# Gate projection of the GLA mixer moved from an fp32 matmul to a split float32r matmul with K = 98, with new operand buffers and reordered waits

A Trainium2 kernel in raw Bass, reviewed for correctness before it was run.

## The reference

~~~python
import math
import jax, jax.numpy as jnp
from jax import lax
import numpy as np
D_MODEL = 2048
BATCH = 1
SEQ = 512
DEPTH = 1
DEC_BATCH = 8
DEC_SEQ = 4
PAST_LEN = 4096
PAGE_SIZE = 128
D_MIX = D_MODEL
D_GLA = D_MIX // 2
GLA_HEADS = 4
GLA_DK = D_GLA // 2 // GLA_HEADS
GLA_DV = D_GLA // GLA_HEADS
GLA_RANK = 16
GLA_TAU = 16.0
GLA_CHUNK = 64
D_CONV = D_MIX // 4
CONV_W = 3
D_CM = D_MIX // 4
CM_HEADS = 4
CM_HD = D_CM // CM_HEADS
CM_CHUNK = 128
D_FF = ((8 * D_MODEL + 3 * 256 - 1) // (3 * 256)) * 256
EPS = 1e-6
IN_SIZES = (GLA_HEADS * GLA_DK, GLA_HEADS * GLA_DK, D_GLA, D_GLA, GLA_RANK,
            D_CONV, D_CONV, D_CONV, D_CM, D_CM)
D_IN = sum(IN_SIZES)
kernel_name = "hybrid_gla_shortconv_chunkmlp_step"
def _split_idx():
    idx, acc = [], 0
    for s in IN_SIZES[:-1]:
        acc += s
        idx.append(acc)
    return idx
def rmsnorm(x, g):
    xf = x.astype(jnp.float32)
    y = xf * lax.rsqrt(jnp.mean(xf * xf, axis=-1, keepdims=True) + EPS)
    return (y * g.astype(jnp.float32)).astype(x.dtype)
def layernorm(x, g, b):
    xf = x.astype(jnp.float32)
    mu = jnp.mean(xf, axis=-1, keepdims=True)
    xc = xf - mu
    y = xc * lax.rsqrt(jnp.mean(xc * xc, axis=-1, keepdims=True) + EPS)
    return (y * g.astype(jnp.float32) + b.astype(jnp.float32)).astype(x.dtype)
def gla_chunked(q, k, v, loga, S0):
    B, L = q.shape[0], q.shape[1]
    C = math.gcd(L, GLA_CHUNK)
    N = L // C
    def blk(t):
        return t.reshape(B, N, C, GLA_HEADS, t.shape[-1]).transpose(0, 3, 1, 2, 4).astype(jnp.float32)
    qb, kb, vb, ab = blk(q), blk(k), blk(v), blk(loga)
    b = jnp.cumsum(ab, axis=3)
    g = b[:, :, :, -1]
    qt = qb * jnp.exp(b)
    kt = kb * jnp.exp(-b)
    kd = kb * jnp.exp(g[:, :, :, None] - b)
    mask = jnp.tril(jnp.ones((C, C), dtype=bool))
    A = jnp.where(mask, jnp.einsum('bhncd,bhnsd->bhncs', qt, kt), 0.0)
    o_intra = jnp.einsum('bhncs,bhnse->bhnce', A, vb)
    dS = jnp.einsum('bhncd,bhnce->bhnde', kd, vb)
    def step(S, inp):
        g_n, dS_n = inp
        return jnp.exp(g_n)[..., None] * S + dS_n, S
    S_fin, S_prev = lax.scan(step, S0.astype(jnp.float32),
                             (jnp.moveaxis(g, 2, 0), jnp.moveaxis(dS, 2, 0)))
    S_prev = jnp.moveaxis(S_prev, 0, 2)
    o = o_intra + jnp.einsum('bhncd,bhnde->bhnce', qt, S_prev)
    o = o.transpose(0, 2, 3, 1, 4).reshape(B, L, GLA_HEADS, GLA_DV)
    return o, S_fin.astype(S0.dtype)
def mixer(xn, S0, conv_buf, w_in, w_a2, b_a, gla_g, conv_w, conv_b, cm_ln_g, cm_ln_b, cm_ws, cm_bs, w_out):
    B, L, _ = xn.shape
    proj = xn @ w_in
    q, k, v, r, a_lr, cb, cc, ch, cu, cv = jnp.split(proj, _split_idx(), axis=-1)
    loga = jax.nn.log_sigmoid((a_lr @ w_a2 + b_a).astype(jnp.float32)) / GLA_TAU
    o, S_new = gla_chunked((q * (GLA_DK ** -0.5)).reshape(B, L, GLA_HEADS, GLA_DK),
                           k.reshape(B, L, GLA_HEADS, GLA_DK),
                           v.reshape(B, L, GLA_HEADS, GLA_DV),
                           loga.reshape(B, L, GLA_HEADS, GLA_DK), S0)
    o = o * lax.rsqrt(jnp.mean(o * o, axis=-1, keepdims=True) + EPS)
    o = o * gla_g.reshape(GLA_HEADS, GLA_DV).astype(jnp.float32)
    o_gla = o.reshape(B, L, D_GLA).astype(xn.dtype) * jax.nn.silu(r)
    z = cc * ch
    zp = jnp.concatenate([conv_buf.astype(z.dtype), z], axis=1)
    conv = conv_b
    for j in range(CONV_W):
        conv = conv + conv_w[j] * zp[:, j:j + L]
    o_conv = cb * conv
    conv_new = zp[:, L:]
    u = jax.nn.gelu(cu, approximate=False)
    vv = layernorm(jax.nn.gelu(cv, approximate=False), cm_ln_g, cm_ln_b)
    T = min(L, CM_CHUNK)
    N = L // T
    vb = vv.reshape(B, N, T, CM_HEADS, CM_HD)
    Wm = jnp.where(jnp.tril(jnp.ones((T, T), dtype=bool)), cm_ws[:, :T, :T], 0.0)
    zc = jnp.einsum('hts,bnshc->bnthc', Wm, vb) + jnp.transpose(cm_bs[:, :T])[None, None, :, :, None]
    o_cm = u * zc.reshape(B, L, D_CM)
    out = jnp.concatenate([o_gla, o_conv, o_cm], axis=-1) @ w_out
    return out, S_new, conv_new, vv
def swiglu(x, w_gate, w_up, w_down):
    return (jax.nn.silu(x @ w_gate) * (x @ w_up)) @ w_down
def setup_inputs(seed: int = 0) -> dict:
    key = jax.random.key(seed)
    ks = jax.random.split(key, 24)
    nrm = lambda k, s: jax.random.normal(k, s, dtype=jnp.float32)
    return {
        "x_prompt": nrm(ks[0], (BATCH, SEQ, D_MODEL)),
        "x_sample": nrm(ks[1], (DEC_BATCH, DEC_SEQ, D_MODEL)),
        "state_gla": nrm(ks[2], (DEPTH, DEC_BATCH, GLA_HEADS, GLA_DK, GLA_DV)),
        "state_conv": nrm(ks[3], (DEPTH, DEC_BATCH, CONV_W - 1, D_CONV)),
        "norm1_g": 1.0 + 0.05 * nrm(ks[4], (DEPTH, D_MODEL)),
        "w_in": nrm(ks[5], (DEPTH, D_MODEL, D_IN)) * D_MODEL ** -0.5,
        "w_a2": nrm(ks[6], (DEPTH, GLA_RANK, GLA_HEADS * GLA_DK)) * GLA_RANK ** -0.5,
        "b_a": 0.1 * nrm(ks[7], (DEPTH, GLA_HEADS * GLA_DK)),
        "gla_g": 1.0 + 0.05 * nrm(ks[8], (DEPTH, D_GLA)),
        "conv_w": nrm(ks[9], (DEPTH, CONV_W, D_CONV)) * CONV_W ** -0.5,
        "conv_b": 0.01 * nrm(ks[10], (DEPTH, D_CONV)),
        "cm_ln_g": 1.0 + 0.05 * nrm(ks[11], (DEPTH, D_CM)),
        "cm_ln_b": 0.01 * nrm(ks[12], (DEPTH, D_CM)),
        "cm_ws": 0.1 * nrm(ks[13], (DEPTH, CM_HEADS, CM_CHUNK, CM_CHUNK)),
        "cm_bs": 1.0 + 0.1 * nrm(ks[14], (DEPTH, CM_HEADS, CM_CHUNK)),
        "w_out": nrm(ks[15], (DEPTH, D_MIX, D_MODEL)) * D_MIX ** -0.5,
        "norm2_g": 1.0 + 0.05 * nrm(ks[16], (DEPTH, D_MODEL)),
        "w_gate": nrm(ks[17], (DEPTH, D_MODEL, D_FF)) * D_MODEL ** -0.5,
        "w_up": nrm(ks[18], (DEPTH, D_MODEL, D_FF)) * D_MODEL ** -0.5,
        "w_down": nrm(ks[19], (DEPTH, D_FF, D_MODEL)) * D_FF ** -0.5,
        "final_g": 1.0 + 0.05 * nrm(ks[20], (D_MODEL,)),
    }
def reference(x_prompt, x_sample, state_gla, state_conv, norm1_g, w_in, w_a2, b_a, gla_g, conv_w, conv_b,
              cm_ln_g, cm_ln_b, cm_ws, cm_bs, w_out, norm2_g, w_gate, w_up, w_down, final_g):
    xp, xs = x_prompt, x_sample
    S0p = jnp.zeros((BATCH, GLA_HEADS, GLA_DK, GLA_DV), dtype=x_prompt.dtype)
    cbp = jnp.zeros((BATCH, CONV_W - 1, D_CONV), dtype=x_prompt.dtype)
    gla_p, conv_p, gla_s, conv_s, cmv_s = [], [], [], [], []
    for l in range(DEPTH):
        lw = (w_in[l], w_a2[l], b_a[l], gla_g[l], conv_w[l], conv_b[l], cm_ln_g[l], cm_ln_b[l],
              cm_ws[l], cm_bs[l], w_out[l])
        hp, Sp, cp, _ = mixer(rmsnorm(xp, norm1_g[l]), S0p, cbp, *lw)
        xp = xp + hp
        xp = xp + swiglu(rmsnorm(xp, norm2_g[l]), w_gate[l], w_up[l], w_down[l])
        hs, Ss, cs, vs = mixer(rmsnorm(xs, norm1_g[l]), state_gla[l], state_conv[l], *lw)
        xs = xs + hs
        xs = xs + swiglu(rmsnorm(xs, norm2_g[l]), w_gate[l], w_up[l], w_down[l])
        gla_p.append(Sp); conv_p.append(cp)
        gla_s.append(Ss); conv_s.append(cs); cmv_s.append(vs)
    y_prompt = rmsnorm(xp, final_g)
    y_sample = rmsnorm(xs, final_g)
    return (y_prompt, y_sample, jnp.stack(gla_p), jnp.stack(conv_p), jnp.stack(gla_s), jnp.stack(conv_s), jnp.stack(cmv_s))
_drawn_inputs = setup_inputs
def setup_inputs(seed=0):
    import zlib
    import numpy as np
    out = dict(_drawn_inputs(seed))
    spreads = {}
    factors = {'gla_g': 3.239, 'conv_b': 8.0, 'cm_ln_b': 5.759, 'cm_bs': 3.194, 'norm2_g': 2.826}
    for name, (base, spread) in spreads.items():
        noise = np.random.default_rng([zlib.crc32(name.encode()), seed]).standard_normal(out[name].shape)
        drawn = base * np.exp(spread * noise) if base else spread * noise
        out[name] = __import__('jax').numpy.asarray(drawn.astype(out[name].dtype))
    for name, factor in factors.items():
        out[name] = (out[name] * factor).astype(out[name].dtype)
    return out
~~~

## The kernel before

This version passed the check below.

Parts that the change does not touch are left out, as marked.

~~~python
from contextlib import ExitStack
import concourse.bass as bass
from concourse import mybir
F32 = mybir.dt.float32
F32R = mybir.dt.float32r
I32 = mybir.dt.int32
ALU = mybir.AluOpType
ACT = mybir.ActivationFunctionType
P = 128
D = 2048
KT = D // P
TP = 512
DB, DS = 8, 4
TS = DB * DS
T = TP + TS
QB = P + DS
TH = T // 2
HEADS, DK, DV, RANK = 4, 128, 256, 16
CHUNK = 64
NCHUNK = TP // CHUNK
PAIRS = NCHUNK // 2
DFF = 5632
FT = DFF // P
EPS = 1e-6
T_Q, T_CV, T_CONV, T_CU, T_R, N_IN = 1, 17, 21, 33, 37, 45
HK = KT // 2
CH = HK * P
RING = 4
SHIFT = 4
BACKWARD = (2, 5)
RAW = 2
NP = 7
NQ = 6
HQ = 6
Q_ORDER = (0, 1, 2, 3, 4, None, 5, 6)
NPQ = len(Q_ORDER)
C_Q = 10
C_T = C_Q + NPQ * NQ
C_OUT = C_T + 2 * (N_IN - T_CV)
MIX_SINGLE_AT = C_OUT - 6
HP = HK // 2
PAIRS_H = (3, 3, 4, 4, 4, 4)
PAIR_AT = tuple(sum(PAIRS_H[:c]) for c in range(len(PAIRS_H)))
NCH = len(PAIRS_H)
BATCHES = KT // 4
C_B = C_OUT + NP * BATCHES
C_ST = C_B + KT
NS = FT + NCH * BATCHES
HID_FORM = (0, 3, 6, 1, 4, 2, 5)
TAIL = NS - BATCHES
C11, C22, C12, C21 = range(4)
PARTS = ((0, 1), (1, 1), (0, 0), (1, 0))
LAST_ORDER = (0, 1, 2, 5, 4, 3, 6)
T_OF = (0, 3, 1, 2)
T_LAST = HK - 1
MIX_ORDER = list(range(HK, KT)) + list(range(HK))
GROUPS = ((0, 2), (2, 4), (4, 6))
VAR1_AT = 8
VT_AT = tuple(C_T + i for i in range(3))
Z_AT = (C_T + 3, C_T + 6)
B_AT = tuple(C_T + 8 + 2 * i for i in range(5))
KDT_AT = C_T + 18
QS_AT = tuple(C_T + 20 + i for i in range(8))
MU_AT, VAR_CM_AT, VVT_AT, ZC_AT = C_T + 19, C_T + 21, C_T + 28, (C_T + 30, C_T + 32)
S_AT = (C_T + 25, C_T + 29, C_T + 32) + tuple(C_T + 33 + 2 * i for i in range(7))
P_AT = tuple(C_T + 34 + 2 * i for i in range(4))
OSQ_AT = C_T + 40
ON_AT = tuple(C_T + 42 + 2 * i for i in range(4))
BLOCKS = tuple((a * TH + at, skip, w) for a in range(2)
               for at, skip, w in ((0, 0, P), (P, 0, P), (TH - P, 3 * P - TH, TH - 2 * P)))
WARM = 18
NV_OUT = 12
SPLIT_AT = {1: 2, 3: 3, 10: 4, 15: 5}
V_G1, V_G2, V_GF, V_GLA, V_CW, V_CB, V_LG, V_LB, NV = 0, 16, 32, 48, 56, 68, 72, 76, 80
A_KINDS = ("var1", "vt", "z", "b", "mu", "var_cm", "vvt", "p", "s", "on")
V_KINDS = A_KINDS + ("kdt", "zc", "qs")
# ... lines 77 to 93 left out
def build(nc, xT, w_alr, w_in, w_kv, w_kc, w_oa, w_out, w_gu, w_d4, w_d3, vecs, wa2, wm, wsbd, bs, s0, cbuf, ident, tri, maskA, maskS,
          bmask, yT, gla_p, gla_s, conv_o, cmv):
    with ExitStack() as ctx:
        def sb(name, shape, dt=F32):
            return ctx.enter_context(nc.sbuf_tensor(name, shape, dt))
        def sem(name):
            return ctx.enter_context(nc.semaphore(name))
# ... lines 101 to 110 left out
        with nc.sbuf_tensor("y_first", [P, 4, HK, TH], F32) as y_first:
# ... lines 112 to 114 left out
        with ExitStack() as late:
            late.enter_context(nc.sbuf_tensor("trunk_head", [P, 9, T], F32))
            hf_hi = late.enter_context(nc.sbuf_tensor("hf_hi", [P, NP, TH], F32R))
            hf_lo = late.enter_context(nc.sbuf_tensor("hf_lo", [P, NP, TH], F32R))
        trunk = sb("trunk", [P, KT, T])
        with nc.sbuf_tensor("y_second", [P, 4, HK, TH], F32) as y_second:
            pass
        with ExitStack() as late:
            sg_hi = late.enter_context(nc.sbuf_tensor("sg_hi", [P, 3, HK, TH], F32R))
            sg_lo = late.enter_context(nc.sbuf_tensor("sg_lo", [P, 3, HK, TH], F32R))
            hst = late.enter_context(nc.sbuf_tensor("hst", [P, 4, T], F32))
            w_22 = late.enter_context(nc.sbuf_tensor("w_22", [P, CH], F32))
            w_12 = late.enter_context(nc.sbuf_tensor("w_12", [P, CH], F32))
            w_s = late.enter_context(nc.sbuf_tensor("w_s", [P, CH], F32))
        with ExitStack() as late:
            th = late.enter_context(nc.sbuf_tensor("th", [P, 4, HQ, TH], F32R))
            tl = late.enter_context(nc.sbuf_tensor("tl", [P, 4, HQ, TH], F32R))
            alr_b = late.enter_context(nc.sbuf_tensor("alr_b", [P, T], F32))
            kv_22 = late.enter_context(nc.sbuf_tensor("kv_22", [P, HQ * P], F32))
            kv_12 = late.enter_context(nc.sbuf_tensor("kv_12", [P, HQ * P], F32))
            kv_s = late.enter_context(nc.sbuf_tensor("kv_s", [P, HQ * P], F32))
            kv_c = late.enter_context(nc.sbuf_tensor("kv_c", [P, CH], F32))
        with ExitStack() as states:
            s0_hi = states.enter_context(nc.sbuf_tensor("s0_hi", [P, 2, 4 * DV], F32R))
            s0_lo = states.enter_context(nc.sbuf_tensor("s0_lo", [P, 2, 4 * DV], F32R))
        with ExitStack() as late:
            late.enter_context(nc.sbuf_tensor("mix_head", [P, KT, T], F32))
            fa_hi = late.enter_context(nc.sbuf_tensor("fa_hi", [P, 3, HP, TH], F32R))
            fa_lo = late.enter_context(nc.sbuf_tensor("fa_lo", [P, 3, HP, TH], F32R))
        mix = sb("mix", [P, KT, T])
        kd = sb("kd", [P, 4, HEADS * DK])
        ov = sb("ov", [3 * TS, HEADS * DV])
        qm = sb("qm", [P, DB * QB + TS], F32R)
        vs4 = qm[:, 0:HEADS * DV]
        kd4 = sb("kd4", [P, HEADS * DK], F32R)
        S = sb("S", [P, HEADS, DV])
        with nc.sbuf_tensor("alw", [P, KT, P], F32R) as alw:
            pass
        S0 = sb("S0", [P, 2, 4 * DV])
        with nc.sbuf_tensor("lnb", [P, T], F32) as lnb:
            pass
        kdm = sb("kdm", [P, 4, DK], F32R)
        ovm = sb("ovm", [3 * TS, HEADS * TS])
        triu = sb("triu", [P, P + TS])
        mA = sb("mA", [P, HEADS * CHUNK], I32)
        mS = sb("mS", [3 * TS, HEADS * TS], I32)
        bm = sb("bm", [P, DB])
        egp = sb("egp", [P, NCHUNK, HEADS])
        egs = sb("egs", [P, HEADS, DB])
        wsb = sb("wsb", [32, 4, TS])
        zp = sb("zp", [P, 2 + TP + DB * (2 + DS)])
        cbs = sb("cbs", [P, 4, 2 * DB])
        o_tok, vs, ATs = ov[0:2 * TS], ov[2 * TS:], ovm[2 * TS:]
# ... lines 168 to 170 left out
        AT = kT
        v = trf[:, 2 * HEADS * T:2 * HEADS * T + 4 * HEADS * DV].rearrange("p (f j e) -> p f j e", f=8, j=4)
        mxf = mix[:].rearrange("p k t -> p (k t)")
        loga = mxf[:, 0:5 * 512].rearrange("p (j d) -> p j d", j=5)
        ex_g, ex_p, ex_n = (mxf[:, (5 + i) * 512:(6 + i) * 512] for i in range(3))
        vvts = mix[0:TS, 4, 0:TP]
        vvt = mix[:, 0:4, 0:TP]
        cmq = mix[:, 10:12, :]
        wmm = S[:].rearrange("p h e -> p (h e)")[:, 0:512]
        bsb = S[:].rearrange("p h e -> p (h e)")[:, 512:1024]
        kdf = kd[:].rearrange("p j d -> p (j d)")
        alr = alr_b[0:2 * RANK + 1, :]
        wa2s = kdf[0:2 * RANK + 1, T:T + HEADS * DK]
        q_first = zp[:, 2:2 + T]
        osq = kdf[:, 0:2 * T].rearrange("p (a t) -> p a t", a=2)
        orstd = kdf[:, 2 * T:3 * T]
        colf = vec[:, V_G1:V_G1 + len(BLOCKS)]
        diag = tmp[:].rearrange("p a t -> p (a t)")[:, 0:len(BLOCKS) * P]
        al_raw = tmp[:].rearrange("p a t -> p (a t)")[:, 0:KT * RANK]
        acc = [ctx.enter_context(nc.psum_tensor(f"acc{i}", [P, 2, 512], F32)) for i in range(2)]
        g01 = ctx.enter_context(nc.psum_tensor("g01", [P, 2, 512], F32))
        g23 = ctx.enter_context(nc.psum_tensor("g23", [P, 2, 512], F32))
        g = [g01[:, 0, :], g01[:, 1, :], g23[:, 0, :], g23[:, 1, :]]
        w_11, w_21 = w_raw[:, 0, :], w_raw[:, 1, :]
        pa, pb, pc, pd = acc[1], acc[0], g01, g23
        opf_hi, opf_lo = (o[:].rearrange("p k t -> p (k t)").rearrange("p (f k t) -> p f k t", f=4, k=HK)
                          for o in (op_hi, op_lo))
# ... lines 198 to 214 left out
        h_dram = nc.dram_tensor("h_dram", (P, KT, T), F32).ap()
        hf_dram = [nc.dram_tensor(f"hf_dram{i}", (NP, P, FT // 2, TH), F32).ap() for i in range(2)]
# ... lines 217 to 328 left out
        plan, order = mixer_plan()
        def number(piece):
            return order.index(piece) + 1
        def parts(kinds, piece):
# ... lines 333 to 358 left out
        def block_a(idx):
            return (w_11, w_s[:], w_s[:], w_12[:], w_11, w_s[:], w_22[:])[idx]
        def rows(b):
            return trunk[:, 4 * b:4 * b + 4, :].rearrange("p (q r) (t c) -> p q r t c", r=2, t=2)
        def pairs_of(s):
# ... lines 364 to 382 left out
        def _(sp):
# ... lines 384 to 400 left out
            for dst, src in ((idn[:], ident), (triu[:], tri), (mA[:], maskA), (mS[2 * TS:], maskS), (bm[:], bmask),
                             (wsb[:], wsbd), (cbs[:], cbuf)):
                sp.dma_start(dst, src).then_inc(mid_in, 16)
            def load_mix_block(s, j):
                if s == 0:
# ... lines 406 to 454 left out
            load_kv_block(0, 4)
            for s in range(1, NQ):
                for j in (1, 3, 0, 4, 2):
                    load_kv_block(s, j)
            for c in range(C_T, C_OUT):
                if c == C_T + 6:
                    sp.wait_ge(chunk_done, C_T)
                    sp.dma_start(wa2s, wa2).then_inc(wa_in, 16)
                if c == C_T + 10:
                    load_s0(0)
                    load_s0(1)
                if c == C_T + 14:
                    sp.wait_ge(inter, number(("z", 1)))
                    sp.dma_start(wmm, wm).then_inc(wm_in, 16)
                    sp.dma_start(bsb, bs.partition_broadcast(P)).then_inc(wm_in, 16)
                for i in range(8):
                    if c == QS_AT[i] + 5:
                        load_s0((i + 2) % 8, (i + 2) // 8)
                    if c == S_AT[2 + i] + 7:
# ... lines 474 to 600 left out
            sp.wait_ge(s0_out[1], 16 * 4)
        @block.gpsimd
        def _(pool):
            nc.gpsimd.memset(one[:], 0.0).then_inc(zeroed, 1)
            pool.wait_ge(zeroed, 1)
            nc.gpsimd.memset(onesf[:], 1.0).then_inc(zeroed, 1)
            pool.wait_ge(zeroed, 2)
            nc.gpsimd.memset(alw[:].bitcast(F32), 0.0).then_inc(zeroed, 1)
            pool.wait_ge(zeroed, 3)
            nc.gpsimd.memset(alr[2 * RANK:2 * RANK + 1, :], 1.0).then_inc(zeroed, 1)
            pool.wait_ge(zeroed, 4)
            nc.gpsimd.memset(zp[:, 0:2], 0.0).then_inc(zeroed, 1)
            pool.wait_ge(zeroed, 5)
            pool.wait_ge(mid_in, 16 * 7)
            pool.wait_ge(wm_in, 16 * 2)
            w3 = wmm.rearrange("p (h t) -> p h t", h=4)
            nc.gpsimd.affine_select(out=w3, in_=w3, compare_op=ALU.is_ge, fill=0.0, base=0,
                                    pattern=[[0, 4], [1, P]], channel_multiplier=-1).then_inc(zeroed, 1)
            pool.wait_ge(zeroed, 6)
            nc.gpsimd.affine_select(out=wsb[:], in_=wsb[:], compare_op=ALU.is_ge, fill=0.0, base=0,
                                    pattern=[[0, 4], [1, TS]], channel_multiplier=-1).then_inc(zeroed, 1)
            for i, a in enumerate((1, 0)):
                pool.wait_ge(factor_copy, i + 1)
                pool.wait_ge(y_scaled, 12 + 8 * i)
                for k in range(NV_OUT, KT, 2):
                    y = trunk[:, k:k + 2, a * TH:(a + 1) * TH]
                    nc.gpsimd.tensor_tensor(y_out[a][k // HP][:, k % HP:k % HP + 2, :], y, rstd[:, a * TH:(a + 1) * TH].unsqueeze(1).to_broadcast([P, 2, TH]),
                                            ALU.mult).then_inc(out_p, 1)
        @block.scalar
        def _(act):
            own, took = Count(), Count()
            def chain(ins):
                ins.then_inc(a_own, 1)
                act.wait_ge(a_own, own.up())
            def load_tables(function):
                chain(nc.scalar.activation(one[:], one[:], function))
            def take():
                act.wait_ge(v_to_a, took.up())
            def split_hi(c, slot):
# ... lines 640 to 642 left out
                nc.scalar.copy(w_hi[:, slot % RING, :], w_raw[:, slot % RAW, :]).then_inc(hi_ready, 1)
            act.wait_ge(zeroed, 1)
            load_tables(ACT.Sqrt)
            act.wait_ge(consts_in, 16)
            act.wait_ge(alr_w_in, 16)
            act.wait_ge(zeroed, 3)
            nc.scalar.copy(alw[:, :, 0:RANK], al_raw.rearrange("p (k m) -> p k m", k=KT)).then_inc(alr_hi, 1)
            for k in range(KT):
                act.wait_ge(x_in[k // 2], 16)
# ... lines 652 to 656 left out
                elif k in SPLIT_AT:
                    split_hi(SPLIT_AT[k], SPLIT_AT[k])
            def early(out, src):
                nc.scalar.copy(two(out), src).then_inc(acc_free, 1)
            def t_hi_kv(i):
# ... lines 662 to 665 left out
            for k in range(KT):
                if k >= 2:
                    act.wait_ge(sq_add, k - 1)
                nc.scalar.activation(tmp[:, k % 2, :], trunk[:, k, :], ACT.Square).then_inc(sq_done, 1)
                if k < 2 * HQ:
                    act.wait_ge(op_rdy, k + 1)
                    nc.scalar.mul(trunk[:, k, :], trunk[:, k, :], vec[:, V_G1 + k:V_G1 + k + 1]).then_inc(x_scaled, 1)
                if k == HK:
                    split_hi(6, 6)
                    act.wait_ge(chunk_done, 4)
                    early(alr[0:2 * RANK, :], g23[0:2 * RANK, :, 0:TH])
                    early(q_first, accv(1))
                if k in (9, 12):
                    split_hi(4 + k // 3, 4 + k // 3)
                if k == 13:
                    act.wait_ge(chunk_done, 6)
                    act.wait_ge(kvt_rdy, 1)
                    early(qT[:, 1, :], accv(2))
                if k in (7, 11):
                    t_hi_kv(k // 4 - 1)
            def split_s0_hi(i):
                act.wait_ge(s0_in[i % 2], 16 * (i // 2 + 1))
                if i >= 2:
                    act.wait_ge(inter, number(("qs", i - 2)))
                if i == 0:
                    act.wait_ge(inter, number(("kdt", 0)))
                nc.scalar.copy(s0_hi[:, i % 2, :], S0[:, i % 2, :]).then_inc(s0_split_h, 1)
            def gate_tile(i, function):
# ... lines 694 to 698 left out
            def post(kind, i):
                act.wait_ge(inter, number((kind, i)))
                last = None
                if kind == "var1":
                    last = nc.scalar.activation(two(rstd[:]), g01[:, :, 0:TH], ACT.Sqrt, bias=EPS, scale=1.0 / D)
                elif kind == "vt":
                    if i:
                        last = nc.scalar.copy(v[:, 4 * i - 2:4 * i, :, :], g23[:].rearrange("p a (j e) -> p a j e", j=4))
                elif kind == "z":
                    js = range(4) if i == 0 else (4,)
# ... lines 709 to 766 left out
            def mix_single_hi():
                act.wait_ge(mix_done, 8)
                act.wait_ge(post_v, parts(V_KINDS, order[-1]))
                act.wait_ge(inter, number(order[-1]))
                act.wait_ge(stored, 16)
                for i in range(2):
# ... lines 773 to 1064 left out
            def copy_factor(a, bank, n):
                act.wait_ge(factor_psum, n)
                nc.scalar.copy(rstd[:, a * TH:(a + 1) * TH], bank[:, 1, 0:TH]).then_inc(factor_copy, 1)
            for idx in range(3):
                block_hi(NS - 1, idx)
# ... lines 1070 to 1098 left out
        def _(pe):
# ... lines 1100 to 1107 left out
            def chunk(c, slot, t, par, ks, start, stop, rhs_hi=op_hi, rhs_lo=op_lo, ready=None):
# ... lines 1109 to 1116 left out
                last.then_inc(chunk_done, 1)
            pe.wait_ge(zeroed, 2)
            for _ in range(WARM):
                nc.tensor.matmul(g01[:, 0, 0:P], onesf[:], onesf[:], start=True, stop=True)
# ... lines 1121 to 1147 left out
            def kd_transposes(i):
                w = P if i < 4 else TS
                for h in range(HEADS):
                    last = nc.tensor.transpose(g[1][0:w, h * P:(h + 1) * P], ex_g[:, h * w:(h + 1) * w], idn[:])
                return last
            def scores(i):
                for h in range(HEADS):
                    for r in (0, CHUNK):
                        tok = slice(i * P + r, i * P + r + CHUNK)
                        nc.tensor.matmul(g[2][r:r + CHUNK, h * P + r:h * P + r + CHUNK], kT[:, h, tok],
                                         qT[:, h, tok], start=True, stop=True)
                    nc.tensor.matmul(g[2][0:CHUNK, h * P + CHUNK:(h + 1) * P], ex_p[:, h * P:h * P + CHUNK],
                                     qT[:, h, i * P + CHUNK:(i + 1) * P], start=True, stop=True)
            def piece(kind, i):
                n = number((kind, i))
                before = order[:n - 1]
                if kind == "qs":
                    before = order[:number(("qs", i - 1 - i % 2) if i > 1 else ("kdt", 0))]
                elif kind == "s" and i >= 2:
                    before = order[:max(number(p) for p in before if p[0] in ("s", "p") or p == ("zc", 0))]
                elif kind == "on" and i:
                    before = order[:number(("on", i - 1))]
                elif kind == "var_cm":
                    before = order[:number(("mu", 0))]
                elif (kind, i) == ("s", 0):
                    before = order[:number(("var_cm", 0))]
                if (kind, i) == ("zc", 0):
                    pe.wait_ge(post_v, parts(V_KINDS, ("vvt", 0)))
                elif any(p[0] in V_KINDS for p in before):
                    pe.wait_ge(post_v, sum(p[0] in V_KINDS for p in before))
                if any(p[0] in A_KINDS for p in before):
                    pe.wait_ge(post_a, sum(p[0] in A_KINDS for p in before))
                if kind == "var1":
                    pe.wait_ge(zeroed, 5)
                    pe.wait_ge(sq_add, KT)
                    last = ones_product(g01, rstd[:])
                elif kind == "z":
                    pe.wait_ge(mid_in, 16 * 7)
                    pe.wait_ge(wa_in, 16)
                    for j in (range(4) if i == 0 else (4,)):
                        rows = P if j < 4 else TS
                        last = nc.tensor.matmul(g[j % 4][0:rows, :], alr[:, j * P:j * P + rows], wa2s,
                                                start=True, stop=True)
                elif kind == "b":
                    if i >= 1:
                        kd_transposes(i - 1)
                        scores(i - 1)
                    w, tr = (P, triu[:, 0:P]) if i < 4 else (TS, triu[0:TS, P:P + TS])
                    for h in range(HEADS):
                        last = nc.tensor.matmul(g[0][:, h * w:(h + 1) * w], loga[0:w, i, h * P:(h + 1) * P], tr,
                                                start=True, stop=True)
                elif kind == "kdt":
                    last = kd_transposes(4)
                elif kind == "mu":
                    pe.wait_ge(cm_sum, 3)
                    last = ones_product(g23, lnb[:])
                elif kind == "var_cm":
                    last = ones_product(g23, lnb[:])
                elif kind == "vvt":
                    for j in range(4):
                        for h in range(4):
                            last = nc.tensor.transpose(g[j][:, h * P:(h + 1) * P],
                                                       mix[:, 12 + h, j * P:(j + 1) * P], idn[:])
                elif kind == "zc":
                    if i == 0:
                        pe.wait_ge(zeroed, 7)
                        for h in range(4):
                            nc.tensor.transpose(g[0][0:TS, h * P:(h + 1) * P], mix[:, 12 + h, TP:T], idn[:])
                    for h in (range(3) if i == 0 else (3,)):
                        for j in range(4):
                            last = nc.tensor.matmul(g[(h + 1) % 4][:, j * P:(j + 1) * P], vvt[:, j, h * P:(h + 1) * P],
                                                    wmm[:, h * P:(h + 1) * P], start=True, stop=True)
                    if i == 1:
                        for h in range(4):
                            last = nc.tensor.matmul(g[1][:, h * TS:(h + 1) * TS], vvts[:, h * P:(h + 1) * P],
                                                    wsb[:, h, :], start=True, stop=True)
                elif kind == "vt":
                    if i == 0:
                        pe.wait_ge(kv_read, 4 * NQ)
                        pe.wait_ge(kv_out, NQ)
                        for f in range(8):
                            last = nc.tensor.transpose(g[f // 4][0:TS, (f % 4) * P:(f % 4 + 1) * P],
                                                       trunk[:, 8 + f, TP:T], idn[:])
                    else:
                        for f in range(4):
                            for j in range(4):
                                last = nc.tensor.transpose(g[f][:, j * P:(j + 1) * P],
                                                           trunk[:, 4 + 4 * i + f, j * P:(j + 1) * P], idn[:])
                elif kind == "p":
                    tok = slice(P * i, P * (i + 1))
                    for h in range(HEADS):
                        for e in range(2):
# ... lines 1240 to 1275 left out
                elif kind == "on":
                    pe.wait_ge(osq_rdy, i + 1)
                    last = ones_product(g01, osq[:, 0, :])
                last.then_inc(inter, 1)
            banks = (pa, pc, pb, pa, pb, pc, pd)
            def tile_half(c):
# ... lines 1282 to 1521 left out
        def _(dve):
            own, took = Count(), Count()
            def chain(ins):
                ins.then_inc(v_own, 1)
                dve.wait_ge(v_own, own.up())
# ... lines 1527 to 1540 left out
            nc.vector.tensor_tensor(alw[:, :, RANK:2 * RANK], al_raw.rearrange("p (k m) -> p k m", k=KT),
                                    f32(alw[:, :, 0:RANK]), ALU.subtract).then_inc(alr_w, 1)
            for k in range(KT):
                op_lo_scaled(k, k + 1, V_G1 + k)
# ... lines 1545 to 1568 left out
            for k in range(KT):
                dve.wait_ge(sq_done, k + 1)
                if k == 0:
                    nc.vector.tensor_copy(rstd[:], tmp[:, 0, :]).then_inc(sq_add, 1)
                else:
                    dve.wait_ge(sq_add, k)
                    nc.vector.tensor_tensor(rstd[:], rstd[:], tmp[:, k % 2, :], ALU.add).then_inc(sq_add, 1)
                if k == HK:
                    split_lo(6, 6)
# ... lines 1578 to 1588 left out
            t_made_kv(2)
            def normalised(out, src, rows=P):
                nc.vector.tensor_tensor(out, src[0:rows, :, 0:TH], two(rstd[0:rows, :]), ALU.mult)\
                    .then_inc(acc_free, 1)
# ... lines 1593 to 1614 left out
            def query_blocks(h):
                q = qT[:, h, TP:T].rearrange("p (b t) -> p b t", b=DB)
                hi, lo = (qm[:, n:n + DB * QB].rearrange("p (b c) -> p b c", b=DB)[:, :, 0:DS] for n in (0, TS))
                chain(nc.vector.tensor_copy(hi, q))
                return nc.vector.tensor_tensor(lo, q, f32(hi), ALU.subtract)
            def split_s0_lo(i):
                if i == 0:
                    chain(nc.vector.memset(f32(qm[:]), 0.0))
                    query_blocks(0)
                dve.wait_ge(s0_split_h, i + 1)
# ... lines 1625 to 1633 left out
                dve.wait_ge(osq_a, 2 * h + 2)
                nc.vector.tensor_tensor(osq[:, 0, :], osq[:, 0, :], osq[:, 1, :], ALU.add).then_inc(osq_rdy, 1)
            def post(kind, i):
                dve.wait_ge(inter, number((kind, i)))
                last = None
                if kind == "var1":
                    dve.wait_ge(post_a, parts(A_KINDS, (kind, i)))
                    chain(nc.vector.reciprocal(rstd[:], rstd[:]))
                    dve.wait_ge(acc_free, 1)
                    last = nc.vector.tensor_tensor(alr[0:2 * RANK, :], alr[0:2 * RANK, :], rstd[0:2 * RANK, :], ALU.mult)
                elif kind == "z":
                    for j in (range(4) if i == 0 else (4,)):
                        rows = P if j < 4 else TS
                        if j < 3:
                            take()
                        else:
                            dve.wait_ge(post_a, parts(A_KINDS, (kind, i)))
                        last = nc.vector.scalar_tensor_tensor(out=loga[0:rows, j, :], in0=g[j % 4][0:rows, :],
                                                              scalar=0.0, in1=loga[0:rows, j, :],
                                                              op0=ALU.min, op1=ALU.subtract)
                elif kind == "b":
                    w = P if i < 4 else TS
                    n, lc = (2, CHUNK) if i < 4 else (DB, DS)
                    tok = slice(i * P, i * P + w)
                    if i >= 1:
                        kd_out(i - 1)
                        scores_out(i - 1)
                    take()
                    take()
                    chain(nc.vector.tensor_copy(ex_g[:, 0:4 * w], g[0][:, 0:4 * w]))
                    b4 = g[0][:, 0:4 * w].rearrange("p (a l) -> p a l", l=lc)
                    x4 = ex_g[:, 0:4 * w].rearrange("p (a l) -> p a l", l=lc)
# ... lines 1666 to 1705 left out
                elif kind == "var_cm":
                    dve.wait_ge(post_a, parts(A_KINDS, (kind, i)))
                    chain(nc.vector.reciprocal(lnb[:], lnb[:]))
                    for h in range(4):
                        last = nc.vector.scalar_tensor_tensor(out=mix[:, 12 + h, :], in0=mix[:, 12 + h, :],
                                                              scalar=vec[:, V_LG + h:V_LG + h + 1], in1=lnb[:],
                                                              op0=ALU.mult, op1=ALU.mult)
                    chain(last)
                    for h in range(4):
                        last = nc.vector.tensor_scalar(mix[:, 12 + h, :], mix[:, 12 + h, :],
# ... lines 1716 to 1727 left out
                            bsb[:, h * P:(h + 1) * P].unsqueeze(1).to_broadcast([P, 4, P]), ALU.add)
                    if i == 1:
                        dve.wait_ge(cmv_out, 16)
                        for h in range(4):
                            last = nc.vector.tensor_tensor(
                                mix[:, 12 + h, TP:T].rearrange("p (b t) -> p b t", b=DB),
                                g[1][:, h * TS:(h + 1) * TS].rearrange("p (b t) -> p b t", b=DB),
                                bsb[:, h * P:h * P + DS].unsqueeze(1).to_broadcast([P, DB, DS]), ALU.add)
                elif kind == "vt":
                    if i == 0:
                        last = nc.vector.tensor_copy(vs.rearrange("t (a e) -> t a e", a=2), g01[0:TS])
                    else:
                        last = nc.vector.tensor_copy(v[:, 4 * i - 4:4 * i - 2, :, :],
                                                     g01[:].rearrange("p a (j e) -> p a j e", j=4))
                elif kind == "p":
                    for h in range(HEADS):
                        ds = g[2 + h // 2][:, (h % 2) * DV:(h % 2 + 1) * DV]
                        if i == 0:
                            last = nc.vector.tensor_copy(S[:, h, :], ds)
# ... lines 1747 to 1755 left out
                elif kind == "s":
                    if i == 0:
                        for r in (0, TS):
                            nc.vector.tensor_copy(ovm[r:r + TS, :].rearrange("s (h t) -> s h t", h=HEADS),
                                                  idn[r:r + TS, r:r + TS].unsqueeze(1).to_broadcast([TS, HEADS, TS]))
                        chain(nc.vector.memset(ATs, 0.0))
                        last = nc.vector.copy_predicated(ATs, mS[2 * TS:], g[2][2 * TS:3 * TS, 0:HEADS * TS])
                    elif i == 1:
# ... lines 1764 to 1881 left out
            def kv_outputs(s, piece):
                q, y = s % 2, kv[:, s]
                dve.wait_ge(chunk_done, done_q(NPQ * s + (5, 5, 6, 7)[piece]))
                if piece == C11:
                    nc.vector.tensor_tensor(y[:, 0, 0:TH], pa[:, q, 0:TH], rstd[:, 0:TH], ALU.mult).then_inc(kv_read, 1)
                elif piece == C22:
                    dve.wait_ge(p5_kv, s + 1)
# ... lines 1889 to 1897 left out
                else:
                    nc.vector.tensor_tensor(y[:, 1, 0:TH], pd[:, q, 0:TH], rstd[:, 0:TH], ALU.mult).then_inc(kv_read, 1)
            def mix_block_lo(s, idx):
                n = NP * s + idx
# ... lines 1902 to 2042 left out
            def add_square(n):
                before = n + 1 if n < KT else n + 2
                dve.wait_ge(hsq_done, n + 1)
                dve.wait_ge(hsq_add, before)
                nc.vector.tensor_tensor(rstd[:], rstd[:], tmp[:, n % 2, :], ALU.add).then_inc(hsq_add, 1)
            def differences(b, made, at):
                nc.vector.tensor_tensor(b[:, 0:2, :], b[:, 1::2, :], b[:, 0:2, :], ALU.subtract).then_inc(made, 1)
# ... lines 2050 to 2180 left out
            dve.wait_ge(acc_free, N_IN)
            nc.vector.memset(rstd[:], 0.0).then_inc(hsq_add, 1)
            dve.wait_ge(x_back, 16 * 4)
            dve.wait_ge(stored, 16)
# ... lines 2185 to 2292 left out
            for s in range(2, NS):
                for idx in range(NP):
# ... lines 2295 to 2326 left out
                    if s == FT + 2 and idx == NP - 1:
                        nc.vector.memset(rstd[:], 0.0).then_inc(hsq_add, 1)
            def add_part(i):
                half = rstd[:, PARTS[i][1] * TH:(PARTS[i][1] + 1) * TH]
# ... lines 2331 to 2366 left out
INS = ("xT", "w_alr", "w_in", "w_kv", "w_kc", "w_oa", "w_out", "w_gu", "w_d4", "w_d3", "vecs", "wa2", "wm", "wsbd", "bs", "s0", "cbuf",
       "ident", "tri", "maskA", "maskS", "bmask")
OUTS = (("yT", (P, 2, KT, TH)), ("gla_p", (HEADS, DK, DV)), ("gla_s", (HEADS, 2, P, 4 * DV)),
        ("conv_o", (P, 4, 2 + 2 * DB)), ("cmv", (P, 4, TS)))
def kernel(**inputs):
# ... lines 2372 to 2395 left out
    wkc = kv[kq:].reshape(KT - 2 * HQ, P, NQ, 2, P).transpose(2, 1, 3, 0, 4).reshape(NQ, P, CH)
    wkv = blocks(kv[:kq])[np.arange(4 * NQ).reshape(NQ, 4)[:, [0, 2, 3, 1]].reshape(-1)]
    gu = np.stack([a["w_gate"][0].reshape(D, FT, P), a["w_up"][0].reshape(D, FT, P)], axis=2).reshape(D, 2 * DFF)
    wgu = blocks(gu)[np.arange(4 * FT).reshape(FT, 4)[:, [0, 2, 3, 1]].reshape(-1)]
    wd = a["w_down"][0].reshape(FT // 2, 2, P, BATCHES, 2, 2, P)
    def down_blocks(part):
        y = np.stack([part[:, k, :, :, :, r, :] for r, k in ((0, 0), (1, 0), (1, 1), (0, 1))])
        return y.transpose(3, 0, 2, 4, 1, 5).reshape(4 * BATCHES, P, -1)
    cols = [feature_major(a[n].reshape(-1, size))[:, :, j] for n, size in
            (("norm1_g", D), ("norm2_g", D), ("final_g", D), ("gla_g", HEADS * DV), ("conv_w", 512), ("conv_b", 512),
             ("cm_ln_g", 512), ("cm_ln_b", 512)) for j in range(a[n].size // size)]
    ws = a["cm_ws"][0]
    wsbd = np.zeros((TS, 4, TS), ws.dtype)
    for b in range(DB):
        wsbd[b * DS:(b + 1) * DS, :, b * DS:(b + 1) * DS] = ws[:, :DS, :DS].transpose(2, 0, 1)
    s, t = np.arange(P)[:, None], np.arange(P)[None, :]
    tri = ((s <= t) & (s // CHUNK == t // CHUNK)) / 16.0
    tri_s = ((s <= t) & (s // DS == t // DS))[:, :TS] / 16.0
    arrays = {
        "xT": feature_major(x),
        "w_alr": wal.reshape(KT, P, RANK).transpose(1, 0, 2),
        "w_in": win,
        "w_kv": wkv,
        "w_kc": wkc,
        "w_oa": down_blocks(wo[:D // 2].reshape(HP, 2, P, BATCHES, 2, 2, P)),
        "w_out": tiles(wo)[1::2],
        "w_gu": wgu,
        "w_d4": np.concatenate([down_blocks(wd[PAIR_AT[c]:PAIR_AT[c] + PAIRS_H[c]]) for c in range(2, NCH)]),
        "w_d3": np.concatenate([down_blocks(wd[PAIR_AT[c]:PAIR_AT[c] + PAIRS_H[c]]) for c in range(2)]),
        "vecs": np.concatenate(cols, axis=1),
        "wa2": np.concatenate([a["w_a2"][0], a["w_a2"][0], a["b_a"][:1]]),
        "wm": ws.transpose(2, 0, 1).reshape(P, 4 * P),
        "wsbd": wsbd,
        "bs": a["cm_bs"][0].reshape(4 * P),
        "s0": a["state_gla"][0].reshape(2, 4, HEADS, DK, DV).transpose(2, 0, 3, 1, 4).reshape(HEADS, 2, P, 4 * DV),
        "cbuf": a["state_conv"][0].reshape(2 * DB, 4, P).transpose(2, 1, 0),
        "ident": np.eye(P, dtype=np.float32),
        "tri": np.concatenate([tri, tri_s], axis=1).astype(np.float32),
        "maskA": np.tile(s % CHUNK <= t[:, :CHUNK], (1, HEADS)).astype(np.int32),
        "maskS": np.tile(((s <= t) & (s // DS == t // DS))[:TS, :TS], (1, HEADS)).astype(np.int32),
        "bmask": (s % TS // DS == t[:, :DB]).astype(np.float32),
    }
    arrays = {n: np.ascontiguousarray(y) for n, y in arrays.items()}
    nc = bacc.Bacc("TRN2", target_bir_lowering=False, num_devices=1, dynamic_dma_scratch_size=1024)
    args = [nc.dram_tensor(n, arrays[n].shape, mybir.dt.from_np(arrays[n].dtype), kind="ExternalInput").ap()
            for n in INS]
    args += [nc.dram_tensor(n, shape, F32, kind="ExternalOutput").ap() for n, shape in OUTS]
# ... lines 2443 to 2445 left out
    cst = r["conv_o"].transpose(2, 1, 0).reshape(2 + 2 * DB, 512)
    gs = r["gla_s"].reshape(HEADS, 2, DK, 4, DV).transpose(1, 3, 0, 2, 4).reshape(1, DB, HEADS, DK, DV)
    return (y[:TP].reshape(1, TP, D), y[TP:].reshape(DB, DS, D), r["gla_p"].reshape(1, 1, HEADS, DK, DV),
            cst[:2].reshape(1, 1, 2, 512), gs, cst[2:].reshape(1, DB, 2, 512),
            r["cmv"].transpose(2, 1, 0).reshape(1, DB, DS, 512))
~~~

## The change

The low-rank gate product (`a_lr @ w_a2 + b_a`) becomes one float32r matmul that keeps fp32-level accuracy. Both operands are split into a rounded high part and a remainder and stacked along the contraction: 32 rows each of hi·hi, hi·lo and lo·hi, plus two rows of -1 that carry the bias as a negated high and low part. The activation side is built in `alr_r` right after the first norm, and the weight side in `wa2_r` while the V transposes run. The new tiles reuse SBUF that `alw`, `S0` and `S` own at other times, and the ones row of `alr` with its memset goes away.

~~~diff
--- before.py
+++ after.py
@@ -16,8 +16,9 @@
 QB = P + DS
 TH = T // 2
 HEADS, DK, DV, RANK = 4, 128, 256, 16
 CHUNK = 64
+KZ = 6 * RANK + 2
 NCHUNK = TP // CHUNK
 PAIRS = NCHUNK // 2
 DFF = 5632
 FT = DFF // P
@@ -146,10 +147,14 @@
         ov = sb("ov", [3 * TS, HEADS * DV])
         qm = sb("qm", [P, DB * QB + TS], F32R)
         vs4 = qm[:, 0:HEADS * DV]
         kd4 = sb("kd4", [P, HEADS * DK], F32R)
+        with nc.sbuf_tensor("wa2_r", [P, HEADS * DK], F32R) as wa2_r:
+            pass
         S = sb("S", [P, HEADS, DV])
         with nc.sbuf_tensor("alw", [P, KT, P], F32R) as alw:
+            pass
+        with nc.sbuf_tensor("alr_r", [P, T], F32R) as alr_r:
             pass
         S0 = sb("S0", [P, 2, 4 * DV])
         with nc.sbuf_tensor("lnb", [P, T], F32) as lnb:
             pass
@@ -178,10 +183,11 @@
         cmq = mix[:, 10:12, :]
         wmm = S[:].rearrange("p h e -> p (h e)")[:, 0:512]
         bsb = S[:].rearrange("p h e -> p (h e)")[:, 512:1024]
         kdf = kd[:].rearrange("p j d -> p (j d)")
-        alr = alr_b[0:2 * RANK + 1, :]
-        wa2s = kdf[0:2 * RANK + 1, T:T + HEADS * DK]
+        alr = alr_b[0:2 * RANK, :]
+        wa2s = kdf[0:KZ, T:T + HEADS * DK]
+        wa2r = wa2_r[0:KZ, :]
         q_first = zp[:, 2:2 + T]
         osq = kdf[:, 0:2 * T].rearrange("p (a t) -> p a t", a=2)
         orstd = kdf[:, 2 * T:3 * T]
         colf = vec[:, V_G1:V_G1 + len(BLOCKS)]
@@ -460,8 +466,9 @@
                 if c == C_T + 6:
                     sp.wait_ge(chunk_done, C_T)
                     sp.dma_start(wa2s, wa2).then_inc(wa_in, 16)
                 if c == C_T + 10:
+                    sp.wait_ge(inter, number(("z", 1)))
                     load_s0(0)
                     load_s0(1)
                 if c == C_T + 14:
                     sp.wait_ge(inter, number(("z", 1)))
@@ -606,18 +613,16 @@
             nc.gpsimd.memset(onesf[:], 1.0).then_inc(zeroed, 1)
             pool.wait_ge(zeroed, 2)
             nc.gpsimd.memset(alw[:].bitcast(F32), 0.0).then_inc(zeroed, 1)
             pool.wait_ge(zeroed, 3)
-            nc.gpsimd.memset(alr[2 * RANK:2 * RANK + 1, :], 1.0).then_inc(zeroed, 1)
+            nc.gpsimd.memset(zp[:, 0:2], 0.0).then_inc(zeroed, 1)
             pool.wait_ge(zeroed, 4)
-            nc.gpsimd.memset(zp[:, 0:2], 0.0).then_inc(zeroed, 1)
-            pool.wait_ge(zeroed, 5)
             pool.wait_ge(mid_in, 16 * 7)
             pool.wait_ge(wm_in, 16 * 2)
             w3 = wmm.rearrange("p (h t) -> p h t", h=4)
             nc.gpsimd.affine_select(out=w3, in_=w3, compare_op=ALU.is_ge, fill=0.0, base=0,
                                     pattern=[[0, 4], [1, P]], channel_multiplier=-1).then_inc(zeroed, 1)
-            pool.wait_ge(zeroed, 6)
+            pool.wait_ge(zeroed, 5)
             nc.gpsimd.affine_select(out=wsb[:], in_=wsb[:], compare_op=ALU.is_ge, fill=0.0, base=0,
                                     pattern=[[0, 4], [1, TS]], channel_multiplier=-1).then_inc(zeroed, 1)
             for i, a in enumerate((1, 0)):
                 pool.wait_ge(factor_copy, i + 1)
@@ -672,9 +677,9 @@
                     nc.scalar.mul(trunk[:, k, :], trunk[:, k, :], vec[:, V_G1 + k:V_G1 + k + 1]).then_inc(x_scaled, 1)
                 if k == HK:
                     split_hi(6, 6)
                     act.wait_ge(chunk_done, 4)
-                    early(alr[0:2 * RANK, :], g23[0:2 * RANK, :, 0:TH])
+                    early(alr, g23[0:2 * RANK, :, 0:TH])
                     early(q_first, accv(1))
                 if k in (9, 12):
                     split_hi(4 + k // 3, 4 + k // 3)
                 if k == 13:
@@ -1177,17 +1182,17 @@
                     pe.wait_ge(post_v, sum(p[0] in V_KINDS for p in before))
                 if any(p[0] in A_KINDS for p in before):
                     pe.wait_ge(post_a, sum(p[0] in A_KINDS for p in before))
                 if kind == "var1":
-                    pe.wait_ge(zeroed, 5)
+                    pe.wait_ge(zeroed, 4)
                     pe.wait_ge(sq_add, KT)
                     last = ones_product(g01, rstd[:])
                 elif kind == "z":
                     pe.wait_ge(mid_in, 16 * 7)
                     pe.wait_ge(wa_in, 16)
                     for j in (range(4) if i == 0 else (4,)):
                         rows = P if j < 4 else TS
-                        last = nc.tensor.matmul(g[j % 4][0:rows, :], alr[:, j * P:j * P + rows], wa2s,
+                        last = nc.tensor.matmul(g[j % 4][0:rows, :], alr_r[0:KZ, j * P:j * P + rows], wa2r,
                                                 start=True, stop=True)
                 elif kind == "b":
                     if i >= 1:
                         kd_transposes(i - 1)
@@ -1209,9 +1214,9 @@
                             last = nc.tensor.transpose(g[j][:, h * P:(h + 1) * P],
                                                        mix[:, 12 + h, j * P:(j + 1) * P], idn[:])
                 elif kind == "zc":
                     if i == 0:
-                        pe.wait_ge(zeroed, 7)
+                        pe.wait_ge(zeroed, 6)
                         for h in range(4):
                             nc.tensor.transpose(g[0][0:TS, h * P:(h + 1) * P], mix[:, 12 + h, TP:T], idn[:])
                     for h in (range(3) if i == 0 else (3,)):
                         for j in range(4):
@@ -1639,9 +1644,14 @@
                 if kind == "var1":
                     dve.wait_ge(post_a, parts(A_KINDS, (kind, i)))
                     chain(nc.vector.reciprocal(rstd[:], rstd[:]))
                     dve.wait_ge(acc_free, 1)
-                    last = nc.vector.tensor_tensor(alr[0:2 * RANK, :], alr[0:2 * RANK, :], rstd[0:2 * RANK, :], ALU.mult)
+                    chain(nc.vector.tensor_tensor(alr, alr, rstd[0:2 * RANK, :], ALU.mult))
+                    nc.vector.tensor_copy(alr_r[2 * RANK:4 * RANK, :], alr)
+                    chain(nc.vector.tensor_copy(alr_r[0:2 * RANK, :], alr))
+                    nc.vector.memset(f32(alr_r[6 * RANK:KZ, :]), -1.0)
+                    last = nc.vector.tensor_tensor(alr_r[4 * RANK:6 * RANK, :], alr, f32(alr_r[0:2 * RANK, :]),
+                                                   ALU.subtract)
                 elif kind == "z":
                     for j in (range(4) if i == 0 else (4,)):
                         rows = P if j < 4 else TS
                         if j < 3:
@@ -1733,8 +1743,18 @@
                                 mix[:, 12 + h, TP:T].rearrange("p (b t) -> p b t", b=DB),
                                 g[1][:, h * TS:(h + 1) * TS].rearrange("p (b t) -> p b t", b=DB),
                                 bsb[:, h * P:h * P + DS].unsqueeze(1).to_broadcast([P, DB, DS]), ALU.add)
                 elif kind == "vt":
+                    if i == 2:
+                        dve.wait_ge(wa_in, 16)
+                        dve.wait_ge(mid_in, 16 * 7)
+                        chain(nc.vector.tensor_copy(wa2r, wa2s))
+                        nc.vector.tensor_tensor(wa2r[2 * RANK:4 * RANK, :], wa2s[2 * RANK:4 * RANK, :],
+                                                f32(wa2r[2 * RANK:4 * RANK, :]), ALU.subtract)
+                        rows = slice(6 * RANK, KZ)
+                        nc.vector.scalar_tensor_tensor(out=wa2r[rows, :], in0=f32(wa2r[rows, :]),
+                                                       scalar=idn[rows, KZ - 1:KZ], in1=wa2s[rows, :],
+                                                       op0=ALU.mult, op1=ALU.subtract)
                     if i == 0:
                         last = nc.vector.tensor_copy(vs.rearrange("t (a e) -> t a e", a=2), g01[0:TS])
                     else:
                         last = nc.vector.tensor_copy(v[:, 4 * i - 4:4 * i - 2, :, :],
@@ -2422,9 +2442,9 @@
         "w_gu": wgu,
         "w_d4": np.concatenate([down_blocks(wd[PAIR_AT[c]:PAIR_AT[c] + PAIRS_H[c]]) for c in range(2, NCH)]),
         "w_d3": np.concatenate([down_blocks(wd[PAIR_AT[c]:PAIR_AT[c] + PAIRS_H[c]]) for c in range(2)]),
         "vecs": np.concatenate(cols, axis=1),
-        "wa2": np.concatenate([a["w_a2"][0], a["w_a2"][0], a["b_a"][:1]]),
+        "wa2": np.concatenate([a["w_a2"][0]] * 6 + [a["b_a"][:1]] * 2),
         "wm": ws.transpose(2, 0, 1).reshape(P, 4 * P),
         "wsbd": wsbd,
         "bs": a["cm_bs"][0].reshape(4 * P),
         "s0": a["state_gla"][0].reshape(2, 4, HEADS, DK, DV).transpose(2, 0, 3, 1, 4).reshape(HEADS, 2, P, 4 * DV),
~~~

## The check

The check is the build for the chip, then a run in the instruction-level simulator with its race detector on. The run must end, and the outputs must be finite and agree with the reference within bounds. The ways it can end:

A. it passes
B. a data race: two accesses to the same memory (SBUF, PSUM or DRAM) that nothing orders, a PSUM bank conflict among them
C. a semaphore race: a wait that different increments can meet, or an increment or clear that is not ordered with a wait and can change what the wait sees
D. deadlock or hang: instructions wait on each other for ever, whether the build finds the cycle, the simulator stops, or the run times out
E. NaN or inf turns up in an output or on the way
F. wrong values: finite, but they differ from the reference by more than the check allows
G. a read of memory that was never written or still holds another tile's data, or an access out of bounds
H. the build refuses the kernel: no space, an operand or instruction that the hardware rules do not allow, or a check of the builder such as low-precision accumulation
I. the chip stops the program with an error

## The review, before the run

**Arithmetic.** Rows 0:32 pair hi(a) with hi(w). Rows 32:64 pair hi(a) with w - hi(w). Rows 64:96 pair a - hi(a) with hi(w). For rows 96:98 the scalar is `idn[rows, KZ - 1:KZ]`, which is 0 on row 96 and 1 on row 97. They become -hi(b) and hi(b) - b, and times -1 they sum to b. Safe.

**Partitions and dtypes.** Starts are 0, 32, 64 and 96, and the two SBUF inputs of each DVE op share a quadrant. A memset through an F32 view of an F32R tile already occurs on `qm` and `alw`. Safe.

**`zeroed`.** Pool now gives one 1, onesf 2, alw 3, zp 4 and the two selects 5 and 6. PE waits 4 for `var1` and 6 for `zc`. Consistent in the lines shown.

**`wa2_r` against its neighbours.** It sits on the first half of `S`, which is `wmm`. The `wm` load waits for `inter` of ("z", 1). Its writes in `post("vt", 2)` come before z0 in the piece order, and PE's `post_v` wait covers them. Safe.

**`wa_in` now awaited by DVE.** SP issues that DMA at iteration C_T+6, so loads through C_T+5 must go out first. With RAW = 2 this needs the low split of C_T+3. DVE should have done that split before the vt 2 post if splits run several chunks ahead. The loop is not shown; a small deadlock risk remains.

**`S0` against `alr_r`.** The new `sp.wait_ge(inter, number(("z", 1)))` orders `load_s0` after the last read. Safe.

**`alr_r` against the K/V weight buffers: the place that deserves the least trust.** All the scoped groups after `trunk` start at the same address. In fp32 words per partition from there:

- K/V group: `th` 0–6528, `tl` –13056, `alr_b` –13600, `kv_22` –14368, `kv_12` 14368–15136, `kv_s` –15904, `kv_c` –16928.
- Mixer group: `mix` 0–8704, `kd` –10752, `ov` –11776, `qm` –12864, `kd4` –13376, `S` –14400, then `alw`/`alr_r`/`S0` from 14400.

`alr_r` is therefore 14400–14944, wholly inside `kv_12`. The old waits fit this map. The `wm` load waited for z1 because `S` covers part of `alr_b`, and `wa2s` waits for `chunk_done` C_T because it lies over `tl`.

The lifetimes cross. `alr_r` is written in DVE's `post("var1")`, whose piece is at `VAR1_AT = 8`. It must stay live until z0 and z1 at C_T+3 and C_T+6, with C_T = 10 + 8·6 = 58. The K/V phase lies between them, and `for s in range(1, NQ)` refills its weight blocks. The old `alr_b` was allocated in the K/V group, beside those buffers, which kept it alive.

`var1` cannot be later than the K/V phase, because `kv_outputs` multiplies by the `rstd` that it finishes. The added S0 wait protects only the later tenant.

For s = 0, the `kv_12` load needs only the old `alw` to be dead, by about `chunk_done` 4. DVE waits for `acc_free` 1 before filling `alr_r`; that says nothing of the `kv_12` DMA or ACT's reads of it. The first consumer of `kv_12` is probably product 3, chunk 13, so DVE's own wait on that load should come after `var1`. The DMA write and the DVE writes are then unordered: a data race.

If hidden waits do order them, later `kv_12` loads still replace `alr_r` with finite weights. The matmul at z0 would then read another tile's data.

**`alw` against `alr_r`.** ACT waits `chunk_done` 4 before `early(alr, ...)`, whose `acc_free` DVE awaits. The old tenant is dead. Safe.

A 0.07, B 0.62, C 0.01, D 0.04, E 0.01, F 0.21, G 0.01, H 0.03, I 0.00
Forecast: B

## The result

The version failed with a data race.

~~~text
RaceCondition: Single-core race (core 0)
WRITE(alr_r) without proper synchronization with prior op WRITE(kv_12) that updates blk_kv_in3 to 32, but this WRITE only waited on blk_kv_in3 >= 16. The prior op is SDMA packets on HWDGE queue of SP (qSPDynamicHW) engines 0,1,2,3,4,5,6,7,8,9,10,11,12,13,14,15 (#31 on engine 0).
Prior Instruction I-105 :  SP DMACopy wait:S[lo_ready]>=12 out=[dt.float32@kv_12_set:[[768, 128], [1, 768]]] in=[dt.float32@w_kv_set+688128:[[768, 128], [1, 768]]] queue=qSPDynamicHW mode=Copy oob_is_err=True cce_op=AluOpType.bypass single_packet=False ant_dge_precooked=True  update:S[blk_kv_in3]+=16
Current Instruction I-16562 : DVE TensorCopy wait:S[v_own]>=2 out=[dt.float32r@alr_r_set+17408:[[544, 32], [1, 544]]] in=[dt.float32@alr_b_set:[[544, 32], [1, 544]]] 
  Fil
~~~

## The repair

A later version passed the same check. Against the failing version:

~~~diff
--- before.py
+++ after.py
@@ -1639,24 +1639,19 @@
                 dve.wait_ge(osq_a, 2 * h + 2)
                 nc.vector.tensor_tensor(osq[:, 0, :], osq[:, 0, :], osq[:, 1, :], ALU.add).then_inc(osq_rdy, 1)
             def post(kind, i):
                 dve.wait_ge(inter, number((kind, i)))
                 last = None
                 if kind == "var1":
                     dve.wait_ge(post_a, parts(A_KINDS, (kind, i)))
                     chain(nc.vector.reciprocal(rstd[:], rstd[:]))
                     dve.wait_ge(acc_free, 1)
-                    chain(nc.vector.tensor_tensor(alr, alr, rstd[0:2 * RANK, :], ALU.mult))
-                    nc.vector.tensor_copy(alr_r[2 * RANK:4 * RANK, :], alr)
-                    chain(nc.vector.tensor_copy(alr_r[0:2 * RANK, :], alr))
-                    nc.vector.memset(f32(alr_r[6 * RANK:KZ, :]), -1.0)
-                    last = nc.vector.tensor_tensor(alr_r[4 * RANK:6 * RANK, :], alr, f32(alr_r[0:2 * RANK, :]),
-                                                   ALU.subtract)
+                    last = nc.vector.tensor_tensor(alr, alr, rstd[0:2 * RANK, :], ALU.mult)
                 elif kind == "z":
                     for j in (range(4) if i == 0 else (4,)):
                         rows = P if j < 4 else TS
                         if j < 3:
                             take()
                         else:
                             dve.wait_ge(post_a, parts(A_KINDS, (kind, i)))
                         last = nc.vector.scalar_tensor_tensor(out=loga[0:rows, j, :], in0=g[j % 4][0:rows, :],
                                                               scalar=0.0, in1=loga[0:rows, j, :],
@@ -1738,18 +1733,24 @@
                             bsb[:, h * P:(h + 1) * P].unsqueeze(1).to_broadcast([P, 4, P]), ALU.add)
                     if i == 1:
                         dve.wait_ge(cmv_out, 16)
                         for h in range(4):
                             last = nc.vector.tensor_tensor(
                                 mix[:, 12 + h, TP:T].rearrange("p (b t) -> p b t", b=DB),
                                 g[1][:, h * TS:(h + 1) * TS].rearrange("p (b t) -> p b t", b=DB),
                                 bsb[:, h * P:h * P + DS].unsqueeze(1).to_broadcast([P, DB, DS]), ALU.add)
                 elif kind == "vt":
+                    if i == 1:
+                        nc.vector.tensor_copy(alr_r[2 * RANK:4 * RANK, :], alr)
+                        chain(nc.vector.tensor_copy(alr_r[0:2 * RANK, :], alr))
+                        nc.vector.memset(f32(alr_r[6 * RANK:KZ, :]), -1.0)
+                        nc.vector.tensor_tensor(alr_r[4 * RANK:6 * RANK, :], alr, f32(alr_r[0:2 * RANK, :]),
+                                                ALU.subtract)
                     if i == 2:
                         dve.wait_ge(wa_in, 16)
                         dve.wait_ge(mid_in, 16 * 7)
                         chain(nc.vector.tensor_copy(wa2r, wa2s))
                         nc.vector.tensor_tensor(wa2r[2 * RANK:4 * RANK, :], wa2s[2 * RANK:4 * RANK, :],
                                                 f32(wa2r[2 * RANK:4 * RANK, :]), ALU.subtract)
                         rows = slice(6 * RANK, KZ)
                         nc.vector.scalar_tensor_tensor(out=wa2r[rows, :], in0=f32(wa2r[rows, :]),
                                                        scalar=idn[rows, KZ - 1:KZ], in1=wa2s[rows, :],
~~~

## Which parts matter

Each of these was run through the same check:

- only the part of the repair at lines 1648 to 1653 (from `chain(nc.vector.tensor_tensor(alr, alr, rstd[0:2 * RANK, :], ALU.mult)`) of the failing version: read memory that it had not written, or went out of bounds ("RuntimeError: Attempt to read data for sbuf tensor alr_r (id: 50) accessed memory that's potentially conflicting with /   - kv_12 (line 135, ")
- only the part of the repair at lines 1747 to 1747 (from `if i == 2:`) of the failing version: failed with a data race, as before

## Why

The new tile `alr_r` was given SBUF that the K/V phase still uses, and it is written before that phase has finished loading there.

The review's map gives the overlap in fp32 words per partition, counted from the common start of the scoped groups. `alr_r` is declared at the place of `S0`, behind `mix`, `kd`, `ov`, `qm`, `kd4` and `S`. That is 8704 + 2048 + 1024 + 1088 + 512 + 1024 = 14400, so `alr_r` covers 14400–14944. `kv_12` follows `th`, `tl`, `alr_b` and `kv_22`, and covers 14368–15136. `alr_r` therefore lies wholly inside `kv_12`. The tool text confirms that the two tiles share bytes.

The first write to `alr_r` is `nc.vector.tensor_copy(alr_r[2 * RANK:4 * RANK, :], alr)` in the `var1` branch of DVE's `post`. The message matches it. The output is `alr_r_set+17408`, and 17408 = 32 · 544 is partition 32; the input is `alr_b`. The wait `v_own` ≥ 2 fits the two `chain` calls before it.

The other access is SP's load of `kv_12` that takes `blk_kv_in3` to 32. One load adds 16, so this is the second. Its source offset is 688128 = 7 · 98304, which is block 7 of `w_kv`. At four blocks per `s`, that is the last block of `s = 1`. By the message, DVE's write was ordered only after 16, the first load. Nothing made it wait for the second, so the two writes are unordered.

A wait for 32 in `var1` would not be a cure. `for s in range(1, NQ)` goes on loading up to `s = 5`, while PE reads `alr_r` in the "z" matmuls at `Z_AT`, chunks 61 and 64 (`C_T` = 58). Later loads would fall on the same bytes in between (not run). The placement has to change, not just the wait.

The repair does this in two parts, and both are needed.

- **Removing the writes from `var1`.** `var1` now ends with the scaled `alr` in `alr_b`, which the K/V group keeps apart from `kv_12`. Alone, this left `alr_r` with no writer, and the run refused a read of `alr_r` as conflicting with `kv_12`.
- **Adding the writes to `("vt", 1)`.** Alone, this left the early writes in `var1`, and the data race came back.

Together they cure the fault. Before ("vt", 0), PE executes `pe.wait_ge(kv_read, 4 * NQ)` and `pe.wait_ge(kv_out, NQ)`. DVE's `post` for ("vt", 1) waits on `inter` for a later piece, so the K/V outputs have been read and `kv_12` is finished with. The place also precedes the ("vt", 2) writes of `wa2_r`, which covers 13376–13888 and so overlaps `alr_b` at 13056–13600. It precedes z0 as well.

The renumbered `zeroed` waits, the `wa2` host layout and the building of `wa2_r`, its bias rows included, are unchanged by the repair and have no part in the failure. So is the added `sp.wait_ge(inter, number(("z", 1)))` before `load_s0`, which orders `alr_r` only against the loads of the later tenant `S0`.

Some points stay open. `load_kv_block` is not shown, so what `lo_ready` ≥ 12 stands for, and which side would land first, cannot be read here. The failing version's numerics were never reached, though the repaired version passed with the same split.

## On a chip

Yes, it would do harm. The overlap follows from the allocations and the tool message, and the Trainium skill's architecture overview calls unsynchronised access to the same memory by independent engines a real hazard. The load could mix with DVE's rows and spoil K/V weights or the gate operand, and later `kv_12` loads would overwrite `alr_r` before the "z" matmuls read it; no chip run is shown.

## The review in hindsight

The review was right in letter and place. The step that decided it was laying both scoped groups out in words and finding `alr_r` "wholly inside `kv_12`", then setting the write in `post("var1")` against the reads at C_T+3 and C_T+6. It also saw that "The added S0 wait protects only the later tenant."

One detail was wrong: the trip. It argued from the `s = 0` load, supposing that DVE's own wait on it "should come after `var1`". The message shows that DVE's write was already ordered after `blk_kv_in3` ≥ 16, and that the conflicting load is the second one, for `s = 1`. The lines that would settle this are left out, and the review marked its claim with "probably". The argument that carries without those lines is the one it put second: later loads reuse `kv_12` within the lifetime of `alr_r`.

It also placed `wa2_r` only on `S` and did not list its overlap with `alr_b` (13376–13600) and `kv_22` (13600–13888). Those overlaps were harmless here, because the reads of `alr` in `var1` come before ("vt", 2) and PE's waits before ("vt", 0) end the K/V phase.

## What to carry to other kernels

When a tile is added to SBUF shared by address between phases, list every tenant of its byte range in every scoped group, not only the neighbours in the source. Compare lifetimes from first write to last read: an operand moved out of a buffer that one phase kept safe may land on a buffer which that phase still refills. If the other tenant is loaded again within that lifetime, check that a wait orders the new tile's first write after the tenant's last use; a wait for an earlier load leaves the later ones to overwrite it.
